# A change to a kernel

A Trainium2 kernel in raw Bass. Each change is traced through the code before it is run; then its result is given, and at the end why.

## The inputs

From the reference program:

~~~python
D_MODEL = 1024
BATCH = 1
SEQ = 256
DEPTH = 1
PLE_DIM = 256
DIFF_HEADS = 4
DIFF_HEAD_DIM = 64
DIFF_WIDTH = DIFF_HEADS * 2 * DIFF_HEAD_DIM
MOBA_HEADS = 8
MOBA_HEAD_DIM = 64
MOBA_WIDTH = MOBA_HEADS * MOBA_HEAD_DIM
MOBA_BLOCK = 256
MOBA_TOPK = 3
ROT_DIM = 16
ROPE_THETA = 500000.0
Q_CHUNK = 128
N_BRANCHES = 2
IN_COLS = 4 * DIFF_WIDTH + 4 * MOBA_WIDTH + N_BRANCHES * D_MODEL
EPS = 1e-6
SUBLN_EPS = 1e-5
D_MIX = D_MODEL
HEAD_DIM = 64
NSA_HEADS = 8
NSA_KV_HEADS = 2
NSA_WIDTH = NSA_HEADS * HEAD_DIM
KV_W = NSA_KV_HEADS * HEAD_DIM
CONV_GROUPS = 8
CONV_WIDTH = D_MIX - NSA_WIDTH
CONV_K = 3
CMP_BLK = 32
CMP_STRIDE = 16
SEL_BLK = 64
SEL_TOPN = 8
WINDOW = 512
Q_BLK = 64
FORCE_SCORE = 1e4
REL_BUCKETS = 32
REL_MAX_DIST = 128
PEER_HEADS = 8
PEER_NKEYS = 128
PEER_EXPERTS = PEER_NKEYS * PEER_NKEYS
PEER_QDIM = 128
PEER_TOPK = 16
PEER_CHUNK = 128
IN_COLS_2 = sum(IN_SIZES)
SPLIT_POINTS = tuple(int(v) for v in np.cumsum(IN_SIZES)[:-1])
def setup_inputs(seed=0):
    out = dict(first_inputs(seed))
    for name, value in second_inputs(seed + 1).items():
        if name != "x":
            out[name + "_2"] = value
    return out
def setup_inputs(seed=0):
    import zlib
    import numpy as np
    out = dict(_drawn_inputs(seed))
    spreads = {}
    factors = {'norm_g': 4.678,
     'lambda_k1': 6.171,
     'lambda_q2': 6.301,
     'lambda_k2': 2.765,
     'subln_g': 8.0,
     'ln_ffn_g_2': 4.019,
     'cmp_pe_k_2': 8.0,
     'cmp_pe_v_2': 3.416,
     'norm_attn_g_2': 4.507,
     'norm_conv_g_2': 4.831}
    for name, (base, spread) in spreads.items():
        noise = np.random.default_rng([zlib.crc32(name.encode()), seed]).standard_normal(out[name].shape)
        drawn = base * np.exp(spread * noise) if base else spread * noise
        out[name] = __import__('jax').numpy.asarray(drawn.astype(out[name].dtype))
    for name, factor in factors.items():
        out[name] = (out[name] * factor).astype(out[name].dtype)
    return out
~~~

## The kernel

This version passes the check below. Parts that the changes do not touch are left out, as marked.

~~~python
from contextlib import ExitStack
import numpy as np
import concourse.bass as bass
from concourse import mybir
F32 = mybir.dt.float32
F32R = mybir.dt.float32r
BF16 = mybir.dt.bfloat16
U32 = mybir.dt.uint32
ALU = mybir.AluOpType
ACT = mybir.ActivationFunctionType
AX = mybir.AxisListType.X
P = 128
T = 256
TT = T // P
D = 1024
KC = D // P
DH = 64
HEADS = 8
HALF = HEADS // 2
NKEYS = 128
TOPK = 16
NEG = -1e30
LOWEST = -3.0e38
# ... lines 24 to 30 stand in the diff
TOPK_STEPS = SOFT_STEP + 3
CMP_N, CMP_PAD = (T - 32) // 16 + 1, 32
RING = 4
HSLOT = D // 2
# ... lines 35 to 89 left out
STEPS, SLOTS = plan()
NSLOT = len(SLOTS)
SLOT_AT = {}
for _n, (_s, _i) in enumerate(SLOTS):
    SLOT_AT.setdefault(_s, _n)
SPLIT = {_n: _k for _k, _n in enumerate(n for n, (s, _) in enumerate(SLOTS) if s[0] not in ("ple", "cmpk", "cmpv"))}
NSPLIT = len(SPLIT)
SLOT_OF_SPLIT = {_k: _n for _n, _k in SPLIT.items()}
POOL_TILES = 48
QUADS = T // 4
# ... lines 100 to 105 stand in the diff
                  ("attn_g", 4), ("conv_g", 4), ("subln_g", 1), ("conv_w", 12), ("b_mod", 48),
                  ("lam", 256), ("rel", 8)):
    PAR[_name] = (_at, _at + _w)
    _at += _w
# ... lines 110 to 112 left out
for _name, _w in (("ident", P), ("perm", P), ("cos", T), ("sin", T), ("mask", TRI), ("iota", P),
# ... lines 114 to 117 left out
def block_program(nc, x_t, p_t, params, consts, weights, c_rows, mods, w2k, w2v, pe, keys, u_t, v_rows, final_rows,
                  bias_dram, g_dram, out_t):
    with ExitStack() as ctx:
        def sb(name, shape, dt=F32):
            return ctx.enter_context(nc.sbuf_tensor(name, shape, dt))
        def sem(name):
            return ctx.enter_context(nc.semaphore(name))
        psum = ctx.enter_context(nc.psum_tensor("psum", [P, 8, 512], F32))
        arena = sb("arena", [P, P, T])
        ring = sb("ring", [P, RING, D])
        xres = sb("xres", [P, KC, T])
# ... lines 129 to 132 left out
        s_sb = sb("s_sb", [P, TT * 2 * HEADS * NKEYS])
        par = sb("par", [P, NPAR])
        ident = sb("ident", [P, P])
        iota = sb("iota", [P, P])
        ones = sb("ones", [P, P])
# ... lines 138 to 140 left out
        std = sb("std", [P, T])
        rstd = sb("rstd", [P, T])
# ... lines 143 to 155 left out
        def flat(a, n):
            return arena[:, a:a + n, :].rearrange("p a b -> p (a b)")
        QK, RAW, DV, MV, SIL, SIG, OT = 0, 16, 32, 36, 40, 48, 64
# ... lines 159 to 163 left out
        XT, GROW, LROW, DIAG, YG = 0, 8, 12, 16, 20
# ... lines 165 to 172 left out
        sel = flat(100, 3).rearrange("p (i k j) -> p i k j", i=TT, k=3)
# ... lines 174 to 190 left out
        def ex_of(p):
            return flat(EX + 3 * (p % 2), 3).rearrange("p (m c) -> p m c", m=2)
        def pt_of(p):
            return flat(PT + 3 * (p % 3), 3).rearrange("p (m c) -> p m c", m=2)
        bias_rows = flat(SC, 12).rearrange("p (h j) -> p h j", h=HEADS)
        def scores_of(i):
            n = 2 * HEADS * NKEYS
            return s_sb[:, n * i:n * i + n].rearrange("p (m h k) -> p m h k", m=2, h=HEADS)
# ... lines 199 to 212 stand in the diff
        diag = flat(DIAG, 4).rearrange("p (c k) -> p c k", c=KC)
        y_gated = flat(YG, 8).rearrange("p (i d) -> p i d", i=TT)
        def y_bank(i, b):
            return psum[:, 2 + 2 * i + b, :]
        def half_of(b):
            return slice(b * HSLOT, b * HSLOT + HSLOT)
# ... lines 219 to 232 left out
        slot_in = [sem(f"slot_in{i}") for i in range(RING)]
# ... lines 234 to 247 left out
        lo0_done = sem("lo0_done")
        lo1_done = sem("lo1_done")
        lo2_done = sem("lo2_done")
        half_used = sem("half_used")
# ... lines 252 to 291 left out
        topk_step = sem("topk_step")
        picked = sem("picked")
        soft_exp = sem("soft_exp")
        act_done = sem("act_done")
# ... lines 296 to 305 stand in the diff
        g_in = sem("g_in")
        weighted = sem("weighted")
        act_hi = sem("act_hi")
        act_lo = sem("act_lo")
        y_done = sem("y_done")
        xt_done = sem("xt_done")
        xt_read = sem("xt_read")
        diag_done = sem("diag_done")
        gate_row_done = sem("gate_row_done")
        gate_row_read = sem("gate_row_read")
# ... lines 316 to 355 left out
        AT = {s: n for n, s in enumerate(a_order)}
# ... lines 357 to 403 left out
        NHALF = n_half
# ... lines 405 to 426 left out
        def _(sp):
            def load_slot(n):
                if n >= RING:
                    if n - RING in SPLIT:
                        k = SPLIT[n - RING]
                        sp.wait_ge(lo0_done, k + 1)
                        sp.wait_ge(lo1_done, k + 1)
                    else:
                        who, value = freer(n - RING)
                        sp.wait_ge(who, value)
                sp.dma_start(ring[:, n % RING, :], weights[n]).then_inc(slot_in[n % RING], 16)
            sp.dma_start(xres[:, :, :], x_t).then_inc(x_in, 16)
            sp.dma_start(par[:, :], params).then_inc(x_in, 16)
            load_slot(0)
            load_slot(1)
            for name, dst in (("ident", ident[:, :]), ("iota", iota[:, :]), ("valid", valid[:, :]),
                              ("cos", cos_t), ("sin", sin_t), ("mask", mask), ("perm", perm)):
                sp.dma_start(dst, consts[:, CST[name][0]:CST[name][1]]).then_inc(small_in, 16)
            sp.dma_start(rel_c[0:33, :], consts[0:33, CST["rev"][0]:CST["fwd"][1]]).then_inc(small_in, 16)
            sp.dma_start(blk(PTOK, 2), p_t).then_inc(small_in, 16)
            sp.dma_start(c_act, c_rows).then_inc(small_in, 16)
# ... lines 448 to 450 left out
            for n in range(RING, NSLOT):
                if n == first2:
                    sp.wait_ge(x_ready, KC)
                    sp.dma_start(w2s[:, 0, :], w2k).then_inc(cmp_in, 16)
                    sp.dma_start(w2s[:, 1, :], w2v).then_inc(cmp_in, 16)
                    for w in range(2):
                        sp.dma_start(win_of(w)[:, 2, :], pe[w]).then_inc(cmp_in, 16)
                load_slot(n)
            def load_tile(src, base, s, n, waits):
                for who, value in waits:
                    sp.wait_ge(who, value)
                sp.dma_start(ring[:, (base + s) % RING, :], src[n]).then_inc(slot_in[(base + s) % RING], 16)
# ... lines 463 to 470 left out
            with sp.Fori(spill_from // RING, (spill_from + QUADS) // RING) as it:
                for s in range(RING):
                    n = it * RING + s
                    load_tile(u_t, NSLOT, s, n, ((lo1_done, NSPLIT + n - RING + 1),))
                    if s % 2:
                        sp.wait_ge(g_read, n - spill_from + 1)
                        at = (it * 2 + s // 2 - spill_from // 2) * (8 * GRP)
                        sp.dma_start(g_dram[:, :, bass.ds(at, 8 * GRP)],
                                     stage[:, s // 2].rearrange("p r t g -> p r (t g)")).then_inc(spilled[s // 2], 16)
            def reload(j):
                sp.dma_start(s_sb[:, :], g_dram[:, j, :]).then_inc(g_in, 16)
            for n in range(spill_from + QUADS, P):
                load_tile(u_t, NSLOT, n % RING, n, ((lo1_done, NSPLIT + n - RING + 1),))
                if n == spill_from + QUADS:
                    for i in range(2):
                        sp.wait_ge(spilled[i], 16 * (QUADS // 4))
                    sp.wait_ge(route_done, QUADS)
                    reload(0)
            def load_v_group(j, more):
# ... lines 490 to 508 stand in the diff
                sp.dma_start(out_t[k // 2][:, half_of(k % 2)], x_rows[:, k // 2, half_of(k % 2)]).then_inc(stored, 16)
            sp.wait_ge(stored, 16 * 4)
        @block.tensor
        def _(pe_):
# ... lines 513 to 524 left out
            def mm(out, lhs, rhs, start, stop, **kw):
                return nc.tensor.matmul(out, lhs, rhs, start=start, stop=stop, **kw)
# ... lines 527 to 575 left out
            for s in STEPS:
# ... lines 577 to 626 left out
                elif kind == "proj":
                    base = 0 if s[1] in FIRST1 + FILL1 else 8
# ... lines 629 to 639 left out
                elif kind == "scores":
# ... lines 641 to 643 left out
                    if p < 8:
                        pe_.wait_ge(rope_done, 16)
                        pe_.wait_ge(v_read, VT[("proj", "mv", 3)] + 1)
                        base = QK if p < 4 else QK + 8
# ... lines 648 to 781 left out
                elif kind == "route":
                    pe_.wait_ge(peer_in, 16)
                    pe_.wait_ge(v_read, NVB)
                    for x in range(4):
                        i, first = x // 2, 4 * (x % 2)
                        if x >= 2:
                            pe_.wait_ge(key_read, x - 1)
                        for m in range(2):
                            for j in range(4):
                                hd = first + j
                                pe_.wait_ge(a_read, filled("wq", hd))
                                last = mm(psum[:, 2 + 2 * (x % 2) + m, j * P:j * P + P],
# ... lines 794 to 812 stand in the diff
                    last.then_inc(act_done if b else half_used, 1)
# ... lines 814 to 848 stand in the diff
                k = NSPLIT + P + s
                pe_.wait_ge(act_hi, n + 1)
                pe_.wait_ge(act_lo, n + 1)
                for b in range(2):
                    pe_.wait_ge(hi_done, 2 * (NSPLIT + P + n) + b + 1)
# ... lines 854 to 860 stand in the diff
                        mm(out, h_hi[:, s % 4, t], w1, first, False)
                        mm(out, h_lo[:, s % 4, t], w1, False, False)
                        last = mm(out, h_hi[:, s % 4, t], w0, False, final)
                    last.then_inc(y_done if b else half_used, 1)
            def turn_residual():
                pe_.wait_ge(act_read, P)
# ... lines 867 to 879 stand in the diff
            with pe_.Fori(1, 6) as it:
                for s in range(4):
                    v_tile(s, it * 4 + s, False, False)
            turn_residual()
# ... lines 884 to 892 left out
        def _(act):
            def empty(n, dst, func=ACT.Copy, cols=None, **kw):
                act.wait_ge(a_done, n + 1)
                src = abuf(n) if cols is None else abuf(n)[:, 0:cols]
                nc.scalar.activation(dst, src, func, **kw).then_inc(a_read, 1)
            def square(src, dst, done):
                nc.scalar.activation(dst, src, ACT.Square).then_inc(done, 1)
# ... lines 900 to 909 left out
            def high(half, src):
                nc.scalar.activation(w_hi[:, half, :], src, ACT.Copy).then_inc(hi_done, 1)
# ... lines 912 to 918 left out
            def high_u(s, n, first):
                for b in range(2):
                    act.wait_ge(slot_in[(NSLOT + s) % RING], slot_count(NSLOT + s, n - s))
                    if first:
                        act.wait_ge(*half_free[NSPLIT - 2 + s, b])
                    elif b:
                        act.wait_ge(act_done, n - 1)
                    else:
                        act.wait_ge(half_used, NHALF + n - 1)
                    at = b * HSLOT
                    high((2 * (NSPLIT + s) + b) % 4, ring[:, (NSLOT + s) % RING, at:at + HSLOT])
            def high_parts(kind, chunks):
                for c in chunks:
                    src, made, free = part_of(kind, c)
                    act.wait_ge(*made)
                    act.wait_ge(*free)
                    nc.scalar.activation(h_hi[:, c, :], src, ACT.Copy).then_inc(part_hi, 1)
# ... lines 936 to 951 left out
            for s in STEPS:
# ... lines 953 to 974 left out
                elif kind == "norm":
# ... lines 976 to 990 left out
                    if k != 1:
                        first = {0: 0, 2: 8, 3: 16}[k]
# ... lines 993 to 1011 left out
                elif kind == "proj" and s[1] in ("kc", "vc"):
                    act.wait_ge(a_done, AT[s] + 1)
                    win = win_of(0 if s[1] == "kc" else 1)
                    for g in range(2):
                        src = abuf(AT[s])[DH * g:DH * g + DH, :]
# ... lines 1017 to 1079 left out
                elif kind in ("cmpk1", "cmpv1"):
# ... lines 1081 to 1083 left out
                    else:
                        n = AT[s + (1,)]
                        act.wait_ge(a_done, n + 1)
                        for r in range(4):
                            rows = slice(32 * r, 32 * r + 32)
# ... lines 1089 to 1091 left out
                elif kind == "cmps":
                    act.wait_ge(cmp_vec, 4)
                    nc.scalar.activation(flat(CSC, 2), flat(CSC, 2), ACT.Exp).then_inc(cmp_exp, 1)
# ... lines 1095 to 1106 left out
                elif kind == "route":
                    for n in range(2):
                        high_u(n, n, True)
                    for x in range(4):
                        i, first = x // 2, 4 * (x % 2)
# ... lines 1112 to 1116 left out
            def gelu(s, n):
                act.wait_ge(act_done, n + 1)
                nc.scalar.activation(arena[:, n, :], psum[:, UBANKS[s % 4], 0:T], ACT.Gelu_apprx_tanh)\
                    .then_inc(act_read, 1)
# ... lines 1121 to 1131 left out
            act.wait_ge(topk_step, SOFT_STEP)
            nc.scalar.activation(blk(106), blk(106), ACT.Exp).then_inc(soft_exp, 1)
            u_loop(SOFT_TILE, POOL_TILES + COPY_LAG)
            act.wait_ge(sel_done, 1)
# ... lines 1136 to 1145 stand in the diff
                gelu(s + 2, first + s - 2)
                copy_quad(s, s, None)
            with act.Fori(first // 4 + 1, (first + QUADS) // 4) as it:
                for s in range(4):
                    high_u(s, it * 4 + s, False)
                    gelu(s + 2, it * 4 + s - 2)
                    copy_quad(s, it * 4 + s - first, it - first // 4)
# ... lines 1153 to 1155 left out
            def high_v(s, n, first):
                for b in range(2):
                    act.wait_ge(slot_in[(NSLOT + P + s) % RING], slot_count(NSLOT + P + s, n - s))
                    if first:
                        act.wait_ge(*((half_used, NHALF + P + n - 1), (act_done, P + n - 1))[b])
                    elif b:
                        act.wait_ge(y_done, n - 1)
                    else:
                        act.wait_ge(half_used, NHALF + P + n - 1)
# ... lines 1165 to 1197 stand in the diff
                act.wait_ge(x3_ready, k + 1)
                nc.scalar.activation(y_gated[:, k // 2, half_of(k % 2)], x_rows[:, k // 2, half_of(k % 2)], ACT.Square,
                                     accum_out=small[:, 16 + k:17 + k]).then_inc(row_squared, 1)
            act.wait_ge(row_ssq, 1)
            nc.scalar.activation(small[:, 22:24], small[:, 20:22], ACT.Sqrt, scale=1.0 / D, bias=eps_c[:, 0:1])\
                .then_inc(row_std, 1)
        @block.gpsimd
        def _(pool):
            def low(k, half, src, hi_value, done):
                pool.wait_ge(hi_done, hi_value)
                nc.gpsimd.tensor_tensor(w_lo[:, half, :], src, w_hi[:, half, :].bitcast(F32), ALU.subtract)\
                    .then_inc(done, 1)
            def load_mod(m):
                if m >= 2:
                    pool.wait_ge(mod_done, m - 1)
                pool.dma_start(flat(MODR[24 <= m < 40] + 4 * (m % 2), 4), mods[m]).then_inc(mod_in[m % 2], 16)
            k_lo = 0
            for s in STEPS:
                kind = s[0]
                while k_lo <= ahead(s):
                    src = ring[:, SLOT_OF_SPLIT[k_lo] % RING, HSLOT:D]
                    low(k_lo, (2 * k_lo + 1) % 4, src, 2 * k_lo + 2, lo1_done)
                    k_lo += 1
                if kind in WIDE:
                    for j in range(KC):
                        while k_lo <= ahead_in(s, j):
                            src = ring[:, SLOT_OF_SPLIT[k_lo] % RING, HSLOT:D]
# ... lines 1225 to 1252 left out
                elif kind == "proj" and s[1] in rope_blocks:
# ... lines 1254 to 1256 left out
                    nc.gpsimd.tensor_tensor(blk(QK + b), blk(RAW + b), cos_t, ALU.mult).then_inc(cos_done, 1)
# ... lines 1258 to 1273 left out
                elif kind == "conv":
                    for b in s[1:]:
                        pool.wait_ge(a_read, filled("proj", f"ch{b}"))
                        nc.gpsimd.tensor_tensor(blk(CONV + 4 + b), blk(CONV + 4 + b), blk(CONV + 8 + b), ALU.mult)\
                            .then_inc(z_done, 1)
                    for b in s[1:]:
                        pool.wait_ge(conv_step, 3 * b + 3)
                        nc.gpsimd.tensor_tensor(blk(OT + b), blk(PROD + b), blk(CONV + b), ALU.mult)\
                            .then_inc(conv_done, 1)
                elif s == ("mix", 0):
# ... lines 1284 to 1312 stand in the diff
            def bc(ap, shape):
                return ap.to_broadcast(shape)
            def inverse(std_value, ready):
                dve.wait_ge(a_read, std_value)
                v.reciprocal(rstd[:, :], std[:, :]).then_inc(rstd_ready, 1)
                dve.wait_ge(rstd_ready, ready)
            def low(half, src, hi_value):
                dve.wait_ge(hi_done, hi_value)
                v.tensor_tensor(w_lo[:, half, :], src, w_hi[:, half, :].bitcast(F32), ALU.subtract)\
                    .then_inc(lo0_done, 1)
            def modulation(m):
# ... lines 1324 to 1327 left out
                v.tensor_tensor_reduce(junk, flat(MODR[24 <= m < 40] + 4 * (m % 2), 4), c_act, 1.0, pcol("b_mod", m),
                                       ALU.mult, ALU.add, mod[:, m:m + 1]).then_inc(mod_done, 1)
            def rope(b):
# ... lines 1331 to 1333 left out
                v.tensor_tensor(tmp, vbuf(n), sin_t, ALU.mult).then_inc(v_read, 1)
# ... lines 1335 to 1337 left out
            v.memset(ones[:, :], 1.0).then_inc(const_set, 1)
# ... lines 1339 to 1351 left out
            for s in STEPS:
# ... lines 1353 to 1359 left out
                if kind == "small":
# ... lines 1361 to 1366 left out
                    v.tensor_tensor(small[:, 4:5], small[:, 3:4], small[:, 2:3], ALU.subtract).then_inc(lam_step, 1)
# ... lines 1368 to 1374 left out
                    for i in range(TT):
                        src = psum[:, 7, 8 * (1 - i) * HEADS:(8 * (1 - i) + CMP_N) * HEADS]
# ... lines 1377 to 1386 left out
                elif kind == "norm":
# ... lines 1388 to 1417 left out
                    first = {0: 0, 2: 8, 3: 16}[k]
# ... lines 1419 to 1437 left out
                elif kind == "proj" and s[1] in ("dv", "mv"):
                    rows = flat(DV if s[1] == "dv" else MV, 4).rearrange("p (i n) -> p i n", i=TT)
# ... lines 1440 to 1539 left out
                elif kind == "cmps":
# ... lines 1541 to 1544 left out
                    for g in range(2):
                        src = psum[:, 6 + g, 0:T].rearrange("p (i c) -> p i c", i=TT)
# ... lines 1547 to 1619 left out
            for i in range(TT):
# ... lines 1621 to 1650 left out
                for k in range(2):
                    dve.wait_ge(picked, 4 * i + k + 1)
                    v.tensor_tensor(cmp_of(k), cmp_of(k), bc(top_f[:, k, :, :].unsqueeze(2), [P, HEADS, TOPK, TOPK]),
                                    ALU.mult).then_inc(picked, 1)
                for k in range(2):
                    dve.wait_ge(picked, 4 * i + k + 3)
# ... lines 1657 to 1663 stand in the diff
            dve.wait_ge(topk_step, at + 1)
            v.tensor_tensor(best, best, bc(gsum[:, 0, :].unsqueeze(2), [P, TT * HEADS, TOPK]), ALU.subtract)\
                .then_inc(topk_step, 1)
            dve.wait_ge(soft_exp, 1)
            v.tensor_reduce(gsum[:, 1, :], best, AX, ALU.add).then_inc(topk_step, 1)
            dve.wait_ge(topk_step, at + 3)
            v.reciprocal(gsum[:, 2, :], gsum[:, 1, :]).then_inc(topk_step, 1)
            dve.wait_ge(topk_step, at + 4)
            for i in range(TT):
                last = v.tensor_tensor(sel[:, i, 2, :].rearrange("p (h k) -> p h k", h=HEADS), best_v[:, i, :, :],
# ... lines 1674 to 1717 stand in the diff
                half = (2 * (NSPLIT + P + s) + 1) % 4
                v.tensor_tensor(w_lo[:, half, :], ring[:, (NSLOT + P + s) % RING, HSLOT:D], w_hi[:, half, :].bitcast(F32),
                                ALU.subtract).then_inc(lo1_done, 1)
# ... lines 1721 to 1743 stand in the diff
            dve.wait_ge(y_done, P)
            for k in range(5):
                if k < 4:
                    cols = half_of(k % 2)
                    v.tensor_tensor(y_gated[:, k // 2, cols], y_bank(k // 2, k % 2), gate_row[:, cols], ALU.mult)\
                        .then_inc(y_scaled, 1)
                if k:
                    dve.wait_ge(y_scaled, k)
                    x = x_rows[:, (k - 1) // 2, half_of((k - 1) % 2)]
                    v.tensor_tensor(x, x, y_gated[:, (k - 1) // 2, half_of((k - 1) % 2)], ALU.add).then_inc(x3_ready, 1)
# ... lines 1754 to 1772 left out
    put("iota", np.tile(np.arange(P, dtype=np.float32), (P, 1)))
# ... lines 1774 to 1777 left out
    for base in (0, DH):
# ... lines 1779 to 1802 left out
    at = np.cumsum([0, 512, 128, 128, 128, 128, 128, 128, 24, 512, 512, 512])
# ... lines 1804 to 1838 left out
        elif k in ("cmpk", "cmpv"):
# ... lines 1840 to 1845 left out
def kernel(**inputs):
# ... lines 1847 to 1865 left out
    arrays = {
# ... lines 1867 to 1877 left out
        "u_t": x["peer_u_2"][0].reshape(P, P, KC, P).transpose(1, 3, 2, 0).reshape(P, P, D),
        "v_rows": x["peer_v_2"][0].reshape(P, P, D).transpose(1, 0, 2),
        "final_rows": np.tile(x["ln_final_g_2"][None, :], (P, 1)),
    }
    nc = bacc.Bacc("TRN2", target_bir_lowering=False, num_devices=1)
# ... lines 1883 to 1889 stand in the diff
    r = run_bass_kernel_spmd(nc, [arrays], core_ids=[0])
    return r.results[0]["out_t"].reshape(1, T, D)
~~~

## The check

Each version is built for the chip and then run in the instruction-level simulator with its race detector on. The run must end, and the outputs must be finite and agree with the reference within bounds. A version can fail by a data race, a semaphore race, a deadlock, NaN or inf, wrong values, a read of memory that it has not written, or a refusal by the build. The simulator fills memory that was never written with NaN and refuses most reads of bytes that still belong to an earlier tile.

## Change 1, to the kernel above

~~~diff
--- before.py
+++ after.py
@@ -24,7 +24,9 @@
 LAM_INIT = 0.8 - 0.6 * float(np.exp(-0.3 * 0))
 EPS, SUBLN_EPS = 1e-6, 1e-5
 SCALE = DH ** -0.5
-UBANKS = (0, 1, 6, 7)
+UBANKS = (0, 1, 0, 1)
+GBANKS = (2, 3, 6, 7)
+XBANKS = (0, 1, 6, 7)
 SOFT_TILE, SEL_TILE = 40, 44
 TILE_STEPS = 12
 SOFT_STEP = 2 * TILE_STEPS + 2
@@ -100,6 +102,7 @@
 COPY_LAG = 4
 GRP = 16
 GROUPS = P // GRP
+LATE = (P - POOL_TILES) // GRP
 PAR = {}
 _at = 0
 for _name, _w in (("norm_g", 8), ("final_g", 8), ("ln_mix_g", 8), ("ln_ffn_g", 8), ("ln_final_g", 8),
@@ -199,14 +202,14 @@
         def cmp_of(k):
             return flat(P - 16 + 8 * k, 8).rearrange("p (h k a) -> p h k a", h=HEADS, k=TOPK)
         ring_keys = flat(120, 4).rearrange("p (h k) -> p h k", h=HEADS)
-        def quads(a):
-            return a.bitcast(BF16).rearrange("p (b t k) -> p b t k", b=2, t=4)
-        hot1, hot2 = quads(flat(120, 2)), quads(s_sb[:, 0:512])
-        wgt = [quads(flat(122 + 2 * x, 2)) for x in range(3)]
-        sel_w = [s_sb[:, 512 + 128 * x:640 + 128 * x].bitcast(BF16) for x in range(3)]
-        rest = [s_sb[:, 1024 + T * x:1024 + T * x + T] for x in range(2)]
-        sel_1, sel_2 = std, rstd
-        stage = s_sb[:, 2048:4096].rearrange("p (b r t g) -> p b r t g", b=2, r=GROUPS, t=8)
+        hot1 = flat(112, 4).rearrange("p (b t k) -> p b t k", b=2, t=4)
+        wgt = flat(116, 4).rearrange("p (b t k) -> p b t k", b=2, t=4)
+        sel_2, sel_w = s_sb[:, 0:T], s_sb[:, T:2 * T]
+        def late_of(bank):
+            return bank.rearrange("p (t r g) -> p t r g", t=4, r=GROUPS)[:, :, GROUPS - LATE:GROUPS, :]
+        def early_of(bank):
+            return bank.rearrange("p (t n) -> p n t", t=4)[:, 0:POOL_TILES, :]
+        stage = s_sb[:, 1024:1024 + 2 * LATE * 8 * GRP].rearrange("p (b r t g) -> p b r t g", b=2, r=LATE, t=8)
         g_back = s_sb[:, :].rearrange("p (t g) -> p g t", g=GRP)
         x_rows = flat(XT, 8).rearrange("p (i d) -> p i d", i=TT)
         gate_row, final_row = flat(GROW, 4), flat(LROW, 4)
@@ -296,10 +299,9 @@
         act_read = sem("act_read")
         sel_done = sem("sel_done")
         sel_read = sem("sel_read")
-        hot2_ready = sem("hot2_ready")
         hot1_ready = sem("hot1_ready")
-        wgt0_ready = sem("wgt0_ready")
         wgt_ready = sem("wgt_ready")
+        early_weighted = sem("early_weighted")
         route_done = sem("route_done")
         g_read = sem("g_read")
         spilled = [sem(f"spilled{i}") for i in range(2)]
@@ -490,19 +492,16 @@
                 for s in range(GRP):
                     n = j * GRP + s
                     load_tile(v_rows, NSLOT + P, s, n, ((lo1_done, NSPLIT + P + n - RING + 1),))
-                    if s == 0 and more == 2:
-                        sp.wait_ge(weighted, GRP // 2)
-                        reload(1)
                     if s == GRP - 1 and more:
-                        sp.wait_ge(weighted, j * (GRP // 2) + GRP)
-                        reload(j + 2)
-            load_v_group(0, 2)
+                        sp.wait_ge(weighted, j * (GRP // 2) + GRP // 2)
+                        reload(j + 1)
+            load_v_group(0, 1)
             load_v_group(1, 1)
             sp.wait_ge(y_done, 16)
             sp.dma_start(final_row, final_rows).then_inc(final_row_in, 16)
-            with sp.Fori(2, GROUPS - 2) as j:
+            with sp.Fori(2, LATE - 1) as j:
                 load_v_group(j, 1)
-            with sp.Fori(GROUPS - 2, GROUPS) as j:
+            with sp.Fori(LATE - 1, GROUPS) as j:
                 load_v_group(j, 0)
             for k in range(4):
                 sp.wait_ge(out_ready, k + 1)
@@ -794,19 +793,17 @@
                                           blk(QP + hd)[DH * m:DH * m + DH, P * i:P * i + P],
                                           ring_keys[DH * m:DH * m + DH, hd, :], True, True)
                         last.then_inc(key_done, 1)
-            def u_tile(s, n, first, by_pool):
+            def u_tile(s, n, first):
                 k = NSPLIT + s
                 if not first:
-                    pe_.wait_ge(act_read, n - 3)
+                    pe_.wait_ge(act_read, n - 1)
                 out = psum[:, UBANKS[s % 4], 0:T]
                 for b in range(2):
                     pe_.wait_ge(hi_done, 2 * (NSPLIT + n) + b + 1)
                     if b:
                         pe_.wait_ge(lo1_done, NSPLIT + n + 1)
-                    elif by_pool:
+                    else:
                         pe_.wait_ge(lo2_done, n + 1)
-                    else:
-                        pe_.wait_ge(lo0_done, NSPLIT + n - POOL_TILES + 1)
                     for c4 in range(4):
                         c = 4 * b + c4
                         last = split_mms(out, (2 * k + b) % 4, c4 * P, (h_hi[:, c, :], h_lo[:, c, :]), c == 0, c == KC - 1)
@@ -814,35 +811,32 @@
             def u_tiles(a, b):
                 with pe_.Fori(a // 4, b // 4) as it:
                     for s in range(4):
-                        u_tile(s, it * 4 + s, False, b <= POOL_TILES)
+                        u_tile(s, it * 4 + s, False)
             pe_.wait_ge(a_read, NA)
             for s in range(4):
-                u_tile(s, s, True, True)
+                u_tile(s, s, s < 2)
             u_tiles(4, SEL_TILE)
             pe_.wait_ge(topk_step, TOPK_STEPS)
             for k in range(3):
                 for i in range(TT):
-                    last = nc.tensor.transpose(psum[:, 4 + k // 2, ((k % 2) * TT + i) * P:((k % 2) * TT + i + 1) * P],
-                                               sel[:, i, k, :], ident[:, :])
+                    at = ((k % 2) * TT + i) * P
+                    last = nc.tensor.transpose(psum[:, 4 + k // 2, at:at + P], sel[:, i, k, :], ident[:, :])
             last.then_inc(sel_done, 1)
             u_tiles(SEL_TILE, POOL_TILES)
             def quad(s, q, first):
                 pe_.wait_ge(hot1_ready, q + 1)
-                pe_.wait_ge(wgt0_ready, q + 1)
                 pe_.wait_ge(wgt_ready, q + 1)
                 if not first:
                     pe_.wait_ge(g_read, q - 3)
                 for j in range(4):
-                    out = psum[:, 2 + s, j * P:j * P + P]
-                    for x in range(3):
-                        last = mm(out, hot1[:, s % 2, j, :], wgt[x][:, s % 2, j, :], x == 0, x == 2)
+                    last = mm(psum[:, GBANKS[s], j * P:j * P + P], hot1[:, s % 2, j, :], wgt[:, s % 2, j, :], True, True)
                 last.then_inc(route_done, 1)
             for s in range(4):
-                u_tile(s, POOL_TILES + s, False, False)
+                u_tile(s, POOL_TILES + s, False)
                 quad(s, s, True)
             with pe_.Fori(POOL_TILES // 4 + 1, (POOL_TILES + QUADS) // 4) as it:
                 for s in range(4):
-                    u_tile(s, it * 4 + s, False, False)
+                    u_tile(s, it * 4 + s, False)
                     quad(s, it * 4 + s - POOL_TILES, False)
             u_tiles(POOL_TILES + QUADS, P)
             def v_tile(s, n, first, final):
@@ -854,7 +848,7 @@
                     if b:
                         pe_.wait_ge(lo1_done, NSPLIT + P + n + 1)
                     else:
-                        pe_.wait_ge(lo0_done, NSPLIT + P - POOL_TILES + n + 1)
+                        pe_.wait_ge(lo0_done, NSPLIT + n + 1)
                     w1, w0 = (w[:, (2 * k + b) % 4, :] for w in (w_hi, w_lo))
                     for i in range(TT):
                         out, t = y_bank(i, b), slice(P * i, P * i + P)
@@ -867,13 +861,13 @@
                 for k in range(4):
                     for c in range(4):
                         nb, t = 4 * (k % 2) + c, slice(P * (k // 2), P * (k // 2) + P)
-                        last = nc.tensor.transpose(psum[:, UBANKS[k], c * P:c * P + P], xres[:, nb, t], ident[:, :])
+                        last = nc.tensor.transpose(psum[:, XBANKS[k], c * P:c * P + P], xres[:, nb, t], ident[:, :])
                     last.then_inc(xt_done, 1)
             def spread_gate():
                 pe_.wait_ge(diag_done, 1)
                 pe_.wait_ge(xt_read, 4)
                 for b in range(2):
-                    mm(psum[:, UBANKS[b], :], ones[:, :], diag[:, 4 * b:4 * b + 4, :].rearrange("p c k -> p (c k)"), True, True)\
+                    mm(psum[:, XBANKS[b], :], ones[:, :], diag[:, 4 * b:4 * b + 4, :].rearrange("p c k -> p (c k)"), True, True)\
                         .then_inc(gate_row_done, 1)
             for s in range(4):
                 v_tile(s, s, s == 0, False)
@@ -1136,10 +1130,9 @@
             def copy_quad(s, q, more):
                 if s % 2 == 0 and more is not None:
                     act.wait_ge(spilled[s // 2], 16 * more)
-                act.wait_ge(route_done, q + 1)
+                act.wait_ge(early_weighted, q + 1)
                 dst = stage[:, s // 2, :, 4 * (s % 2):4 * (s % 2) + 4, :].rearrange("p r t g -> p t r g")
-                src = psum[:, 2 + s, :].rearrange("p (t r g) -> p t r g", t=4, r=GROUPS)
-                nc.scalar.activation(dst, src, ACT.Copy).then_inc(g_read, 1)
+                nc.scalar.activation(dst, late_of(psum[:, GBANKS[s], :]), ACT.Copy).then_inc(g_read, 1)
             first = POOL_TILES + COPY_LAG
             for s in range(4):
                 high_u(s, first + s, False)
@@ -1165,33 +1158,35 @@
                     at = b * HSLOT
                     high((2 * (NSPLIT + P + s) + b) % 4, ring[:, (NSLOT + P + s) % RING, at:at + HSLOT])
             def high_act(s, n, count, first):
-                act.wait_ge(weighted, count)
+                if count is not None:
+                    act.wait_ge(weighted, count)
                 if first:
-                    act.wait_ge(act_done, P)
+                    act.wait_ge(early_weighted, QUADS)
+                    act.wait_ge(half_used, NHALF + P)
                 else:
                     act.wait_ge(y_done, n - 3)
                 nc.scalar.activation(h_hi[:, s, :], arena[:, n, :], ACT.Copy).then_inc(act_hi, 1)
             for s in range(4):
                 high_v(s, s, s < 2)
-                high_act(s, s, s // 2 + 1, True)
+                high_act(s, s, None, True)
             def act_tiles(a, b):
                 with act.Fori(a // 4, b // 4) as it:
                     for s in range(4):
                         high_v(s, it * 4 + s, False)
-                        high_act(s, it * 4 + s, it * 2 + s // 2 + 1, False)
+                        high_act(s, it * 4 + s, None if b <= POOL_TILES else it * 2 + s // 2 + 1 - POOL_TILES // 2, False)
             act_tiles(4, 28)
             for n in range(28, 48):
                 high_v(n % 4, n, False)
-                high_act(n % 4, n, n // 2 + 1, False)
+                high_act(n % 4, n, None, False)
                 if n < 32:
                     k = n - 28
                     act.wait_ge(xt_done, k + 1)
                     act.wait_ge(y_done, 24)
-                    nc.scalar.activation(x_rows[:, k // 2, half_of(k % 2)], psum[:, UBANKS[k], :], ACT.Copy).then_inc(xt_read, 1)
+                    nc.scalar.activation(x_rows[:, k // 2, half_of(k % 2)], psum[:, XBANKS[k], :], ACT.Copy).then_inc(xt_read, 1)
                 if n in (40, 41):
                     b = n - 40
                     act.wait_ge(gate_row_done, b + 1)
-                    nc.scalar.activation(gate_row[:, half_of(b)], psum[:, UBANKS[b], :], ACT.Copy).then_inc(gate_row_read, 1)
+                    nc.scalar.activation(gate_row[:, half_of(b)], psum[:, XBANKS[b], :], ACT.Copy).then_inc(gate_row_read, 1)
             act_tiles(48, P)
             nc.scalar.activation(small[:, 60:62], eps_c[:, :], ACT.Sqrt)
             for k in range(4):
@@ -1284,29 +1279,13 @@
                     pool.wait_ge(masked_done, 8)
                     pool.wait_ge(rope_done, 16)
                     pool.dma_start(ring_keys, keys).then_inc(peer_in, 16)
-            def low_tile(base, s, n, both):
-                src = ring[:, (NSLOT + base + s) % RING, :]
-                k = NSPLIT + base + s
-                if both:
-                    low(k, 2 * k % 4, src[:, 0:HSLOT], 2 * (NSPLIT + base + n) + 1, lo2_done)
-                else:
-                    pool.wait_ge(lo0_done, NSPLIT + base - POOL_TILES + n + 1)
-                low(k, (2 * k + 1) % 4, src[:, HSLOT:D], 2 * (NSPLIT + base + n) + 2, lo1_done)
-            with pool.Fori(0, POOL_TILES // 4) as it:
+            def low_tile(s, n):
+                src, k = ring[:, (NSLOT + s) % RING, :], NSPLIT + s
+                low(k, 2 * k % 4, src[:, 0:HSLOT], 2 * (NSPLIT + n) + 1, lo2_done)
+                low(k, (2 * k + 1) % 4, src[:, HSLOT:D], 2 * (NSPLIT + n) + 2, lo1_done)
+            with pool.Fori(0, P // 4) as it:
                 for s in range(4):
-                    low_tile(0, s, it * 4 + s, True)
-            with pool.Fori(POOL_TILES // 4, (POOL_TILES + QUADS) // 4) as it:
-                for s in range(4):
-                    low_tile(0, s, it * 4 + s, False)
-                    q = it * 4 + s - POOL_TILES
-                    pool.wait_ge(hot2_ready, q + 1)
-                    for x in (1, 2):
-                        w = sel_w[x][:, bass.ds(q * 4, 4)].unsqueeze(2).to_broadcast([P, 4, P])
-                        last = nc.gpsimd.tensor_tensor(wgt[x][:, s % 2, :, :], hot2[:, s % 2, :, :], w, ALU.mult)
-                    last.then_inc(wgt_ready, 1)
-            with pool.Fori((POOL_TILES + QUADS) // 4, P // 4) as it:
-                for s in range(4):
-                    low_tile(0, s, it * 4 + s, False)
+                    low_tile(s, it * 4 + s)
         @block.vector
         def _(dve):
             v = nc.vector
@@ -1657,7 +1636,6 @@
                     last = v.tensor_reduce(sel[:, i, k, :].rearrange("p (h k) -> p h k", h=HEADS), cmp_of(k), AX, ALU.add)
                 last.then_inc(topk_step, 1)
                 dve.wait_ge(topk_step, at + 3)
-            low_u = lambda s, n: low(2 * (NSPLIT + s) % 4, ring[:, (NSLOT + s) % RING, 0:HSLOT], 2 * (NSPLIT + n) + 1)
             at = 2 * TILE_STEPS
             best = best_v[:, :, :, :].rearrange("p i h k -> p (i h) k")
             v.tensor_copy(gsum[:, 0, :], best[:, :, 0]).then_inc(topk_step, 1)
@@ -1674,44 +1652,35 @@
                                        bc(gsum[:, 2, HEADS * i:HEADS * i + HEADS].unsqueeze(2), [P, HEADS, TOPK]), ALU.mult)
             last.then_inc(topk_step, 1)
             dve.wait_ge(sel_done, 1)
-            v.tensor_copy(sel_1[:, :], psum[:, 4, 0:T])
-            v.tensor_copy(sel_2[:, :], psum[:, 4, T:2 * T])
-            v.tensor_copy(sel_w[0], psum[:, 5, 0:T]).then_inc(sel_read, 1)
-            dve.wait_ge(sel_read, 1)
-            for x, whole in enumerate((psum[:, 5, 0:T], rest[0])):
-                v.tensor_tensor(rest[x], whole, sel_w[x], ALU.subtract).then_inc(sel_read, 1)
-                dve.wait_ge(sel_read, 2 * x + 2)
-                v.tensor_copy(sel_w[x + 1], rest[x]).then_inc(sel_read, 1)
-                dve.wait_ge(sel_read, 2 * x + 3)
-            def one_hots(s, q, first):
-                def of(x):
-                    return bc(x[:, bass.ds(q * 4, 4)].unsqueeze(2), [P, 4, P])
-                if not first:
+            v.tensor_copy(sel_2, psum[:, 4, T:2 * T]).then_inc(sel_read, 1)
+            v.tensor_copy(sel_w, psum[:, 5, 0:T]).then_inc(sel_read, 1)
+            dve.wait_ge(sel_read, 2)
+            def one_hots(q):
+                if q >= 2:
                     dve.wait_ge(route_done, q - 1)
-                columns = bc(iota[:, :].unsqueeze(1), [P, 4, P])
-                v.tensor_tensor(hot2[:, s % 2, :, :], columns, of(sel_2), ALU.is_equal).then_inc(hot2_ready, 1)
-                v.tensor_tensor(hot1[:, s % 2, :, :], columns, of(sel_1), ALU.is_equal).then_inc(hot1_ready, 1)
-                dve.wait_ge(hot2_ready, q + 1)
-                v.tensor_tensor(wgt[0][:, s % 2, :, :], hot2[:, s % 2, :, :], of(sel_w[0]), ALU.mult)\
-                    .then_inc(wgt0_ready, 1)
-            for s in range(4):
-                low_u(s, POOL_TILES + s)
-                one_hots(s, s, s < 2)
-            with dve.Fori(POOL_TILES // 4 + 1, (POOL_TILES + QUADS) // 4) as it:
-                for s in range(4):
-                    low_u(s, it * 4 + s)
-                    one_hots(s, it * 4 + s - POOL_TILES, False)
-            with dve.Fori((POOL_TILES + QUADS) // 4, P // 4 - 2) as it:
-                for s in range(4):
-                    low_u(s, it * 4 + s)
+                rows = iota[:, :].unsqueeze(1).to_broadcast([P, 4, P])
+                v.tensor_tensor(hot1[:, q % 2, :, :], rows, bc(psum[:, 4, 4 * q:4 * q + 4].unsqueeze(2), [P, 4, P]), ALU.is_equal)\
+                    .then_inc(hot1_ready, 1)
+                for t in range(4):
+                    at = 4 * q + t
+                    last = v.tensor_scalar(wgt[:, q % 2, t, :], iota[:, :], sel_2[:, at:at + 1], sel_w[:, at:at + 1],
+                                           ALU.is_equal, ALU.mult)
+                last.then_inc(wgt_ready, 1)
+            def weigh_early(q):
+                dve.wait_ge(route_done, q + 1)
+                if q == 0:
+                    dve.wait_ge(act_read, POOL_TILES)
+                a = arena[:, 0:POOL_TILES, 4 * q:4 * q + 4]
+                v.tensor_tensor(a, early_of(psum[:, GBANKS[q % 4], :]), a, ALU.mult).then_inc(early_weighted, 1)
+            for q in range(QUADS):
+                one_hots(q)
+                if q >= 1:
+                    weigh_early(q - 1)
+            weigh_early(QUADS - 1)
             def weigh(j, k):
                 dve.wait_ge(g_in, j * 16 + 16)
-                a = arena[:, bass.ds(j * GRP + 2 * k, 2), :]
+                a = arena[:, bass.ds(POOL_TILES + j * GRP + 2 * k, 2), :]
                 v.tensor_tensor(a, a, g_back[:, 2 * k:2 * k + 2, :], ALU.mult).then_inc(weighted, 1)
-            dve.wait_ge(act_read, GRP)
-            for k in range(GRP // 2):
-                low_u(k % 4, P - GRP // 2 + k)
-                weigh(0, k)
             def low_v(s, n):
                 low(2 * (NSPLIT + P + s) % 4, ring[:, (NSLOT + P + s) % RING, 0:HSLOT], 2 * (NSPLIT + P + n) + 1)
                 dve.wait_ge(hi_done, 2 * (NSPLIT + P + n) + 2)
@@ -1721,23 +1690,29 @@
                 dve.wait_ge(act_hi, n + 1)
                 v.tensor_tensor(h_lo[:, s % 4, :], arena[:, n, :], h_hi[:, s % 4, :].bitcast(F32), ALU.subtract)\
                     .then_inc(act_lo, 1)
-            def low_group(j):
+            def low_group(j, more):
                 for s in range(GRP):
                     low_v(s, j * GRP + s)
-                    if 4 <= s < 12:
-                        weigh(j + 1, s - 4)
+                    if more and s in (4, 5, 7, 8, 10, 11, 13, 14):
+                        weigh(j, (4, 5, 7, 8, 10, 11, 13, 14).index(s))
+            dve.wait_ge(lo1_done, NSPLIT + P)
+            for s in range(2):
+                low_v(s, s)
             dve.wait_ge(act_read, P)
-            dve.wait_ge(lo1_done, NSPLIT + P)
-            with dve.Fori(0, 2) as j:
-                low_group(j)
+            for s in range(2, GRP):
+                low_v(s, s)
+                if s in (4, 5, 7, 8, 10, 11, 13, 14):
+                    weigh(0, (4, 5, 7, 8, 10, 11, 13, 14).index(s))
+            with dve.Fori(1, 2) as j:
+                low_group(j, True)
             dve.wait_ge(y_done, 28)
             for c in range(KC):
                 last = v.tensor_scalar(diag[:, c, :], ident[:, :], mod[:, 40 + c:41 + c], None, ALU.mult)
             last.then_inc(diag_done, 1)
-            with dve.Fori(2, GROUPS - 1) as j:
-                low_group(j)
-            for s in range(GRP):
-                low_v(s, (GROUPS - 1) * GRP + s)
+            with dve.Fori(2, LATE) as j:
+                low_group(j, True)
+            with dve.Fori(LATE, GROUPS) as j:
+                low_group(j, False)
             dve.wait_ge(xt_read, 4)
             dve.wait_ge(gate_row_read, 2)
             dve.wait_ge(final_row_in, 16)
@@ -1883,7 +1858,7 @@
     arrays = {k: np.ascontiguousarray(v) for k, v in arrays.items()}
     args = [nc.dram_tensor(k, v.shape, F32, kind="ExternalInput").ap() for k, v in arrays.items()]
     bias_dram = nc.dram_tensor("bias_rows", (P, HEADS, TRI), F32, kind="Internal").ap()
-    g_dram = nc.dram_tensor("routing_weights", (P, GROUPS, T * GRP), F32, kind="Internal").ap()
+    g_dram = nc.dram_tensor("routing_weights", (P, LATE, T * GRP), F32, kind="Internal").ap()
     out_t = nc.dram_tensor("out_t", (TT, P, D), F32, kind="ExternalOutput").ap()
     names = list(arrays)
     block_program(nc, **dict(zip(names, args)), bias_dram=bias_dram, g_dram=g_dram, out_t=out_t)
~~~

### Trace

1. The hunks, in order.
- Constants: `UBANKS` becomes (0,1,0,1); new `GBANKS` (2,3,6,7), `XBANKS` (0,1,6,7), `LATE` = (128-48)/16 = 5.
- Views: `hot1` = `flat(112, 4)`, `wgt` = `flat(116, 4)`, both fp32; `sel_2`, `sel_w` in `s_sb[:, 0:512]`; `stage` = `s_sb[:, 1024:2304]`; `late_of`, `early_of`.
- Semaphores: `hot2_ready`, `wgt0_ready` go, `early_weighted` comes.
- SP: `reload(j + 1)` after `weighted`; loop bounds use `LATE`.
- PE: `u_tile` waits `act_read >= n-1` and `lo2_done`; `quad` is one matmul per column block into `GBANKS[s]`; `v_tile` count of `lo0_done`; `XBANKS`.
- ACT: `copy_quad` waits `early_weighted`; `high_act` first waits change.
- Pool: both low halves of all 128 u tiles.
- DVE: new `one_hots`, `weigh_early`, shifted `weigh`, reordered `low_v`.
- `g_dram` shrinks to `LATE` groups.

2. U banks. Tile n writes bank n%2. `gelu(s + 2, n - 2)` reads `UBANKS[(s+2)%4]`, the same parity. PE waits `act_read >= n-1`, meaning gelu of tile n-2 has read the bank: tile 2 needs 1, tile 127 needs 126. ACT issues `high_u(n)` then `gelu(n-2)`, which needs only `act_done >= n-1`. No cycle forms here.

3. Do `hot1` and `wgt` (arena rows 112 to 119) meet the gelu output `arena[:, n, :]`? Quads run beside u tiles 48 to 111. `gelu(112)` waits `act_done >= 113`, raised by a matmul of tile 112, issued after quad 63. The Trainium skill, "TensorE: Matmul & The Clock Gate", states that matmuls complete in program order, and quad 63 waited `hot1_ready` and `wgt_ready` at 64. Closed. `one_hots(q)` rewrites slot q%2 behind `route_done >= q-1`, which is quad q-2. The earlier `cmp_of` use of these rows ends before `topk_step` reaches `TOPK_STEPS`, which gates `sel_done`.

4. G banks. `quad` writes bank `GBANKS[s]`, DVE reads it after `route_done >= q+1`, ACT after `early_weighted >= q+1`, and PE rewrites after `g_read >= q-3`. The three engines form a chain. `early_of` is [P,48,4], `late_of` is [P,4,5,16], matching `dst`; the spill moves 5 x 128 elements into `g_dram` of [P,5,4096]. DVE alone reads banks 4 and 5 now; each tensor_tensor has one PSUM input. `weigh_early(0)` waits `act_read >= 48`; gelu(47) precedes `copy_quad(0)`, which follows tile 52 on ACT. PE needs `g_read >= 1` only at quad 4, after tile 52, so the loop runs.

5. `lo0_done` counts. With `low_u` removed, DVE's `low_v(n)` raises it to NSPLIT+n+1, as `v_tile` now waits. Pool raises `lo2_done` 128 times. SP's `lo1_done` wait no longer has the Pool wait on `lo0_done`, but Pool itself reads both halves; the second `low` completes across all cores after each core did the first in its own order.

6. Reloads. `reload(0)` waits both `spilled` and `route_done >= 64`, so `stage`, `sel_2`, `sel_w` are dead. `weigh(j, k)` writes rows 48+16j+2k, all after `act_read >= P`. Group j waits `weighted >= 8j+8`, then reloads j+1, for j = 0..3: five loads in all, `g_in` up to 80, and weigh(4) waits 80. `high_act(48)` has it=12: 24+0+1-24 = 1; n=127: 62+1+1-24 = 40 = 5 x 8. Counts agree. The weigh of rows 48 onward is done at tile 4, long before use.

7. The early `low_v(0)`, `low_v(1)` ahead of `act_read >= P`. They follow `lo1_done >= NSPLIT+P`, which needs `high_u(127)`. `low_v` waits `act_hi >= n+1`. ACT's lines 1153 to 1155 are left out, so the place of the last two gelus is not seen. `high_v(0, first)` waits `half_used >= NHALF+P-1` and `act_done >= P-1`; `high_v(1)` waits `half_used >= NHALF+P` and `act_done >= P`. These come from PE's u tiles, whose own waits are on ACT and Pool; the quads between them wait on DVE's `one_hots`, all issued before `low_v(0)`. The `w_lo` slots that DVE writes are covered through `hi_done`. No cycle is visible.

8. `high_act` first wait. The old line was `act.wait_ge(act_done, P)`; the new one is `half_used >= NHALF + P`. It guards the write `h_hi[:, s, :]`, s = 0..3. In `u_tile`, b=0 reads chunks c = 0..3 of `h_hi`, `h_lo` and raises `half_used`; b=1 reads chunks 4..7. The value NHALF+128 is the b=0 half of tile 127, the last reader of chunks 0..3. The increments come from one engine in order. Closed for `h_hi`. DVE writes `h_lo[:, 0, :]` after `act_hi >= 1`, so it inherits that order.

9. The read in `high_act(0)`: `arena[:, 0, :]`, written by gelu, then by `weigh_early`; `early_weighted >= QUADS` covers all 64 column groups. DVE's own read of that row follows `act_hi`. Rows 0 to 47 need no `weighted`.

10. PE's `v_tile(0)` writes `y_bank` 2 to 5 with `first`. Banks 2, 3 were last read by `copy_quad(60)`, `copy_quad(61)` on ACT. `act_hi >= 1` comes from a later ACT instruction, and PE's quads waited `g_read` only to 60. Is there a real wait? SP waits `g_read >= n - spill_from + 1` before each spill, up to 64, and loads tile spill_from+QUADS afterwards; PE consumes later tiles through `slot_in` and `hi_done`. That chain orders it. Banks 4, 5 were last read by `one_hots(63)`, behind `hot1_ready` 64, and the `sel_read` copies.

11. `XBANKS` 0,1,6,7: `turn_residual` waits `act_read >= P` for banks 0, 1; banks 6, 7 are covered by the chain of step 10. `x_rows` rows 0 to 7 are written after `y_done >= 24`; `diag` rows 16 to 19 after `y_done >= 28`; `final_row` after `y_done >= 16`. No weigh touches these rows later.

12. DVE neighbours. In `one_hots` the four `tensor_scalar` writes are disjoint, and only the last increments `wgt_ready`; two fp32 pointer scalars share a dtype, and `sel_read >= 2` precedes them. `weigh_early` writes disjoint columns. `weigh(0, 0)` at s=4: `g_in >= 16`. SP cycle: at group 0, s=15, SP loads tile 15 (needs `lo1_done` of tile 11), then waits `weighted >= 8`, given at DVE s=14, which needs tile 14, already loaded. `final_row` waits `y_done >= 16` after group 1. The `g_in` value 16(j+1) cannot be met by mixed loads, since each reload waits on weighs of the previous one.

13. Operands. The quad matmul takes fp32 on both sides into 128 columns; the passing form of `spread_gate` aside, the Trainium skill lists no bar on fp32 matmul and describes fp32 weight loads. Each has start and stop, disjoint columns, and clears bits only. `dve.Fori(1, 2)` is a one-trip loop. The DVE quad loop is now unrolled, 64 x 6 instructions.

14. Weighing. No fault follows from the printed lines. The riskiest new access is the early overwrite of `h_hi[:, 0:4]` and `h_lo`, closed by `act.wait_ge(half_used, NHALF + P)`; next is the read in place of `arena[:, 0:48]`, closed by `act_read >= POOL_TILES` and `early_weighted >= QUADS`. The remaining risk is a race in left-out lines. The forecast is a pass.

Verdict before the run: it passes the check (chance of passing: 66 in 100).

### Result

The version passed the check. It also gave the right result on a Trainium2 chip.

## Why change 1 passed

A near version failed with a data race:

~~~text
PsumBankConflict: PSUM bank conflict (core 0): Activation READ(psum) and the earlier DVE READ(psum) both use PSUM bank 2, partitions 0-31, and nothing orders them: the earlier instruction is DVE instruction #847 and engine Activation is only synchronized with DVE instructions through #846.
Prior Instruction I-11453 : DVE TensorTensor wait:S[act_read]>=48 out=[dt.float32@arena_set:[[32768, 128], [256, 48], [1, 4]]] in=[dt.float32@psum_set+1024:[[4096, 128], [1, 48], [128, 4]], dt.float32@arena_set:[[32768, 128], [256, 48], [1, 4]]] op=AluOpType.mult  update:S[early_weighted]++1
[cut]
~~~

From that version to this one (the hunks that bear on the fault; 7 others are left out):

~~~diff
--- before.py
+++ after.py
@@ -1130,7 +1131,7 @@
                 if s % 2 == 0 and more is not None:
                     act.wait_ge(spilled[s // 2], 16 * more)
-                act.wait_ge(route_done, q + 1)
+                act.wait_ge(early_weighted, q + 1)
                 dst = stage[:, s // 2, :, 4 * (s % 2):4 * (s % 2) + 4, :].rearrange("p r t g -> p t r g")
-                nc.scalar.activation(dst, late_of(psum[:, 2 + s % 2, :]), ACT.Copy).then_inc(g_read, 1)
+                nc.scalar.activation(dst, late_of(psum[:, GBANKS[s], :]), ACT.Copy).then_inc(g_read, 1)
             first = POOL_TILES + COPY_LAG
             for s in range(4):
@@ -1671,5 +1672,5 @@
                     dve.wait_ge(act_read, POOL_TILES)
                 a = arena[:, 0:POOL_TILES, 4 * q:4 * q + 4]
-                v.tensor_tensor(a, early_of(psum[:, 2 + q % 2, :]), a, ALU.mult).then_inc(early_weighted, 1)
+                v.tensor_tensor(a, early_of(psum[:, GBANKS[q % 4], :]), a, ALU.mult).then_inc(early_weighted, 1)
             for q in range(QUADS):
                 one_hots(q)
~~~

The most fragile place was the routing bank, which the change gives two readers: `weigh_early` on DVE and `copy_quad` on ACT. The Trainium skill, "PSUM — Partial Sum Buffer", states the rule: two engines on one bank and quadrant at once collide, a read against a read included, even on disjoint columns.

In the near version `copy_quad` waited `act.wait_ge(route_done, q + 1)`, the same count that releases `weigh_early`, so nothing ordered the two readers. The message's earlier instruction I-11453 is `weigh_early(0)`: it waits `act_read >= 48`, reads from `psum_set+1024` (2 x 512, bank 2) with 48 x 4 elements, and raises `early_weighted`. The ACT instruction is cut from the message, which names only an Activation read of bank 2; in the diff that read is `copy_quad`, whose `psum[:, 2 + s % 2, :]` is bank 2 at q = 0.

This version keeps it right with `act.wait_ge(early_weighted, q + 1)`: ACT reads `late_of(psum[:, GBANKS[s], :])` only after DVE's read of that bank has completed. The new banks do not cure it, since `GBANKS[0]` is still bank 2. That wait alone on the near version: not run.

In the kernel before the change the `route_done` wait was enough, because `copy_quad` was the only reader of a quad's result. The simulator pass shows the ordering; the right result on the chip is a separate run.

The trace in hindsight. Step 4 decided it: it set down the chain `route_done`, `early_weighted`, `g_read` over each `GBANKS` bank, though it did not state the read-against-read rule, and step 14 ranked the `h_hi` overwrite as riskier.

Step 6 is false in "The weigh of rows 48 onward is done at tile 4": tile 4 weighs rows 48 and 49 only; the last, `weigh(4, 7)`, comes at tile 78 for rows 126 and 127.

Steps 2, 3, 7, 8 and 10 rested partly on left-out lines (`u_loop`, the top-k steps, the last gelus, `NHALF`, `spill_from`), and step 13 on finding no bar to fp32 matmuls. The result settles these: the build accepted it, and no race or deadlock was reported.

To carry over. When a change adds a second engine as reader of a PSUM bank and quadrant, check that one reader is ordered after the other's completion, as here by a wait on its semaphore. A shared wait on the producer leaves the two reads unordered, even on disjoint columns.
